# A change to a kernel

A Trainium2 kernel in raw Bass. Each change is traced through the code before it is run; then its result is given, and at the end why.

## The inputs

From the reference program:

~~~python
D_MODEL = 1024
BATCH = 1
SEQ = 1024
DEPTH = 2
N_MEM = 256
D_MAIN = D_MODEL
N_POOL_GROUPS = 4
POOL_WINDOWS = (2, 4, 8, 16)
POOL_GROUP = D_MAIN // N_POOL_GROUPS
FOX_HEADS = 16
FOX_HEAD_DIM = D_MAIN // FOX_HEADS
MEM_HEADS = 4
MEM_HEAD_DIM = 128
D_MEM = MEM_HEADS * MEM_HEAD_DIM
D_MIX = D_MAIN + D_MEM
D_IN = 2 * D_MIX
N_A = DEPTH // 2
N_B = DEPTH - N_A
Q_BLOCK = 128
ALPHA = (2 * DEPTH) ** 0.25
BETA = (8 * DEPTH) ** -0.25
LN_EPS = 1e-5
DEPTH_2 = 1
MIX_WIDTH = D_MODEL
GMLP_WIDTH = MIX_WIDTH // 2
RWKV_WIDTH = MIX_WIDTH - GMLP_WIDTH
HEAD_DIM = 64
GMLP_HEADS = GMLP_WIDTH // HEAD_DIM
RWKV_HEADS = RWKV_WIDTH // HEAD_DIM
CHUNK = 128
DECAY_LORA = 32
ICLR_LORA = 32
GATE_LORA = 96
RWKV_PROJ = 3 * RWKV_WIDTH + DECAY_LORA + ICLR_LORA + GATE_LORA
IN_WIDTH = 2 * GMLP_WIDTH + RWKV_PROJ
N_GROUPS = 4
EXPERTS_PER_GROUP = 8
N_EXPERTS = N_GROUPS * EXPERTS_PER_GROUP
TOP_K = 2
EXPERT_HIDDEN = 512
MOE_BLOCK = 128
RMS_EPS = 1e-6
GN_EPS = 64e-5
def setup_inputs(seed=0):
    out = dict(first_inputs(seed))
    for name, value in second_inputs(seed + 1).items():
        if name != "x":
            out[name + "_2"] = value
    return out
def setup_inputs(seed=0):
    import zlib
    import numpy as np
    out = dict(_drawn_inputs(seed))
    spreads = {}
    factors = {'mem': 2.888,
     'w_mem_kv': 2.747,
     'pool_scale': 3.359,
     'ada_b_2': 4.137,
     'norm1_g_2': 3.245,
     'gmlp_ln_w_2': 8.0,
     'gmlp_ln_b_2': 8.0,
     'gmlp_bs_2': 3.234,
     'rwkv_w2_2': 8.0,
     'rwkv_k_k_2': 21.809,
     'rwkv_k_a_2': 4.827,
     'rwkv_gn_w_2': 8.0,
     'rwkv_gn_b_2': 39.903,
     'norm2_g_2': 3.248,
     'router_group_b_2': 8.0,
     'router_expert_b_2': 25.15}
    for name, (base, spread) in spreads.items():
        noise = np.random.default_rng([zlib.crc32(name.encode()), seed]).standard_normal(out[name].shape)
        drawn = base * np.exp(spread * noise) if base else spread * noise
        out[name] = __import__('jax').numpy.asarray(drawn.astype(out[name].dtype))
    for name, factor in factors.items():
        out[name] = (out[name] * factor).astype(out[name].dtype)
    return out
~~~

## The kernel

This version passes the check below. Parts that the changes do not touch are left out, as marked.

~~~python
import math
from contextlib import ExitStack
import concourse.bass as bass
from concourse import mybir
F32 = mybir.dt.float32
F32R = mybir.dt.float32r
BF16 = mybir.dt.bfloat16
I32 = mybir.dt.int32
U32 = mybir.dt.uint32
ALU = mybir.AluOpType
ACT = mybir.ActivationFunctionType
X = mybir.AxisListType.X
P = 128
D = 1024
S = 1024
NT = S // P
ND = D // P
HALF = 512
# ... lines 19 to 26 left out
MEM_HEADS = 4
MEM_SCALE = 128.0 ** -0.5
NY = ND + MEM_HEADS
# ... lines 30 to 37 left out
        self.banks, self.full, self.free = banks, full, free
# ... lines 39 to 42 left out
        before = self.n - len(self.banks)
        return self.banks[self.at[key] % len(self.banks)], (before if before > 0 else None)
    def next(self):
        before = self.n + 1 - len(self.banks)
# ... lines 47 to 58 left out
class Env:
    def __init__(self, nc, ctx):
        self.nc, self.ctx = nc, ctx
# ... lines 62 to 67 left out
    def run(self, stage, *args, **options):
        self.of_stage = []
        stage(self.nc, self, *args, **options)
        self.nc.clear_and_free_semaphores(self.of_stage)
        self.nc.all_engine_barrier()
        self.of_stage = None
    def sb(self, name, shape, dt=F32, ctx=None, **options):
        return (ctx or self.ctx).enter_context(self.nc.sbuf_tensor(name, shape, dt, **options))
# ... lines 76 to 83 left out
class SplitX:
    def __init__(self, nc, E, name):
        self.nc, self.E = nc, E
        self.hi_set = E.sem(name + "_x_hi_set")
    def round(self, act):
        for d in range(ND):
            self.nc.scalar.copy(self.E.x_hi[:, d, :], self.E.xT[:, d, :]).then_inc(self.hi_set, 1)
    def rest(self, dve):
        E = self.E
# ... lines 93 to 95 left out
class SplitProducts:
    def __init__(self, nc, E, name, st, used):
        self.nc, self.E, self.used = nc, E, used
        self.slots = [E.sb(f"{name}_{i}", [P, ND, P], ctx=st) for i in range(2)]
        self.landed = [E.sem(f"{name}_landed{i}") for i in range(2)]
        self.hi, self.lo = ([E.sb(f"{name}_{x}{i}", [P, ND, P], F32R, ctx=st) for i in range(2)] for x in ("hi", "lo"))
# ... lines 102 to 107 left out
    def split_weights(self, pool, end):
        for n in range(self.ahead, end):
# ... lines 110 to 113 left out
            self.nc.gpsimd.tensor_copy(self.hi[b][:], self.slots[b][:]).then_inc(self.hi_set, 1)
            pool.wait_ge(self.hi_set, n - self.ahead + 1)
            self.nc.gpsimd.tensor_tensor(self.lo[b][:], self.slots[b][:], self.hi[b][:].bitcast(F32), ALU.subtract).then_inc(self.split, 1)
    def project(self, pe, bank, n, hf):
        E, cols = self.E, slice(hf * HALF, (hf + 1) * HALF)
        if n < self.ahead:
            hi, lo = E.w0_hi[n], E.w0_lo[n]
        else:
            pe.wait_ge(self.split, n - self.ahead + 1)
            hi, lo = self.hi[n % 2], self.lo[n % 2]
# ... lines 124 to 128 left out
def stage_constants(nc, E, A):
    with ExitStack() as st:
# ... lines 131 to 136 left out
        turned = Ring(E.banks[0:4], E.sem("turn_full"), E.sem("turn_free"))
        turned2 = Ring(E.banks[4:8], E.sem("turn2_full"), E.sem("turn2_free"))
# ... lines 139 to 142 left out
        with nc.Block() as block:
            @block.sync
            def _(sp):
# ... lines 146 to 151 left out
                wv = A["w_mem_kv"][0].rearrange("(c p) n -> p c n", p=P)
                for i in range(2):
                    sp.dma_start(E.kv_w[i][:], wv[:, :, i * HALF:(i + 1) * HALF]).then_inc(E.kv_landed[i], 16)
# ... lines 155 to 209 left out
def stage_memory_kv(nc, E, A):
    with ExitStack() as st:
        halves, landed = E.kv_w, E.kv_landed
        ring = Ring(E.banks, E.sem("mkv_full"), E.sem("mkv_free"))
        split = SplitX(nc, E, "kv")
        with nc.Block() as block:
# ... lines 216 to 232 left out
            def _(act):
# ... lines 234 to 237 left out
                for m in range(NM):
                    act.wait_ge(ring.full, ring.nth(("v", m)))
                    nc.scalar.copy(E.mv[:, m, :], ring.bank(("v", m))[:])
# ... lines 241 to 247 left out
            def _(pool):
                hi_set = E.sem("w0_first_hi_set")
                for i in range(2):
# ... lines 251 to 253 left out
                    nc.gpsimd.tensor_tensor(E.w0_lo[i], E.w0[i], E.w0_hi[i].bitcast(F32), ALU.subtract)
# ... lines 255 to 257 left out
class MemoryAttention:
    def __init__(self, nc, E, layer, ringA, ringD, st):
        self.nc, self.E, self.ringA, self.ringD = nc, E, ringA, ringD
        n = f"{layer}"
# ... lines 262 to 293 left out
        for hf in range(NH):
# ... lines 295 to 318 left out
    def gate(self, dve, h):
        nc, ring = self.nc, self.ringD
        for hf in range(NH):
            dve.wait_ge(ring.full, ring.nth(("o", h, hf)))
            cols = slice(hf * HALF, (hf + 1) * HALF)
            nc.vector.tensor_tensor(self.E.yT[:, ND + h, cols], ring.bank(("o", h, hf))[:], self.E.yT[:, ND + h, cols], ALU.mult).then_inc(ring.free, 1)
# ... lines 325 to 335 left out
    def evacuate(self, act, h):
        nc, ring = self.nc, self.ringA
        for tp in range(NT // 2):
# ... lines 339 to 341 left out
            nc.scalar.copy(self.probsT[:, :, tp * 2 * P:(tp + 1) * 2 * P],
                           ring.bank(("t", h, tp)).rearrange("p (m n) -> p m n", m=NM)).then_inc(ring.free, 1)
def stage_layer0(nc, E, A):
    with ExitStack() as st:
# ... lines 346 to 352 left out
        ringA = Ring(E.banks[0:4], E.sem("l0A_full"), E.sem("l0A_free"))
        ringD = Ring(E.banks[4:8], E.sem("l0D_full"), E.sem("l0D_free"))
# ... lines 355 to 381 left out
        with nc.Block() as block:
# ... lines 383 to 411 left out
            def _(sp):
# ... lines 413 to 422 left out
                sp.dma_start(E.wo_first[0], wo_rows[:, 0, :]).then_inc(E.wo_first_landed[0], 16)
                sp.wait_ge(ringD.full, ringD.nth(("o", G - 1, NH - 1)))
                sp.dma_start(E.wo_first[1], wo_rows[:, 1, :]).then_inc(E.wo_first_landed[1], 16)
# ... lines 426 to 429 left out
            def _(act):
                def gates(g):
                    for kind, c in (("g", 0), ("g", 1), ("m", 0)):
                        for hf in range(NH):
                            key = (kind, g, c, hf)
                            act.wait_ge(ringA.full, ringA.nth(key))
                            to = E.yT[:, 2 * pool_of[g] + c if kind == "g" else ND + g, :]
# ... lines 437 to 444 left out
            def _(dve):
# ... lines 446 to 450 left out
                def pool_mean(g, c):
# ... lines 452 to 460 left out
                    nc.vector.scalar_tensor_tensor(pm[c][:, PAD:S], before[:, 2 * PAD:PAD + S], 1.0 / window, u[:, 2 * PAD:PAD + S],
                                                   ALU.mult, ALU.subtract)
                    link(dve, nc.vector.tensor_tensor(edge[:], before[:, PAD:2 * PAD], E.icount[:, pool_of[g], :], ALU.mult))
                    link(dve, nc.vector.tensor_tensor(pm[c][:, 0:PAD], edge[:], u[:, PAD:2 * PAD], ALU.subtract))
                    dve.sem_inc(pm_set, 1)
                evacuate_dve(dve, 0)
                for g in range(G):
# ... lines 468 to 476 left out
                    for c in range(2):
                        for hf in range(NH):
# ... lines 479 to 483 left out
                            nc.vector.scalar_tensor_tensor(E.yT[:, k, cols], ringD.bank(key)[:], E.pool_scale[:, k:k + 1],
                                                           E.yT[:, k, cols], ALU.mult, ALU.mult).then_inc(ringD.free, 1)
# ... lines 486 to 488 left out
        self.nc, self.E, self.ring, self.rows_set, self.to, self.scale, self.shift = nc, E, ring, rows_set, to, scale, shift
        self.rows = [E.sb(f"{name}_rows{i}", [P, D], ctx=st) for i in range(2)]
# ... lines 491 to 521 left out
            for k in range(4):
                c = 4 * h + k
                last = nc.scalar.activation(self.to[:, c, t * P:(t + 1) * P], ring.bank(("t", t, h))[:, k * P:(k + 1) * P], ACT.Identity,
                                            bias=self.shift[:, c:c + 1], scale=self.scale[:, c:c + 1])
            last.then_inc(ring.free, 1)
def stage_out(nc, E, A, layer, rows_in, rows_out, modulate=False, whole=NY):
    n = f"{layer}"
# ... lines 529 to 541 stand in the diff
        shift = E.sb("ln_shift" + n, [P, D], ctx=st)
        stats = E.sb("ln_stats" + n, [P, 2, 6], ctx=st)
        mv = E.sb("ln_mv" + n, [P, 2], ctx=st)
        dev = E.sb("ln_dev" + n, [P, 1], ctx=st)
        rstd = E.sb("ln_rstd" + n, [P, 1], ctx=st)
        NX = 2 if SPLIT else 3
        xs = [E.sb(f"x_tile{n}_{i}", [P, D], ctx=st) for i in range(NX)]
# ... lines 549 to 552 left out
        ringD = Ring(E.banks[0:4], E.sem("outD_full" + n), E.sem("outD_free" + n))
        ringA = Ring(E.banks[4:8], E.sem("outA_full" + n), E.sem("outA_free" + n))
        norm = NormTurn(nc, E, "n1", ringA, st, rows_set, E.xT, E.mod[:, ND:2 * ND], E.mod[:, 0:ND]) if modulate else None
        with nc.Block() as block:
            @block.tensor
            def _(pe):
# ... lines 559 to 569 left out
                for t in range(NT):
                    banks = []
                    for hf in range(2):
                        bank, free = ringD.take(("y", t, hf))
                        wait(pe, ringD.free, free)
                        banks.append(bank)
                    by_chunk = [(c, hf) for c in range(NY) for hf in range(2)]
                    by_half = [(c, hf) for hf in range(2) for c in range(NY)]
                    for c, hf in by_chunk if t < NT - 1 else by_half:
                        first, final = c == 0, c == NY - 1
                        if t == 0 and layer == 0 and c < 2:
                            pe.wait_ge(E.wo_first_landed[c], 16)
                        elif t == 0 and c < whole and c % 2 == 0:
                            pe.wait_ge(wo_landed[c // 2], 16)
                        if t == 0 and c >= whole:
                            pe.wait_ge(wo_split, c - whole + 1)
                        if c == whole and hf == 0:
# ... lines 587 to 598 stand in the diff
                        if layer == 1 and t == NT - 1 and c == whole - 1 and hf == 1:
                            last.then_inc(whole_used, 1)
                    if t > 0:
                        turn(t - 1)
                keep_warm(nc, E, pe, ringD, 30 if modulate else 14)
                turn(NT - 1)
                keep_warm(nc, E, pe, ringD, 10)
            @block.sync
            def _(sp):
                def load_x(t):
                    if t >= NX:
                        sp.wait_ge(stored[t % NX], 16 * (t // NX))
                        sp.wait_ge(ringA.full, ringA.nth(("t", t - NX, 1)))
# ... lines 612 to 618 stand in the diff
                    load_x(t)
                for t in range(NT):
                    sp.wait_ge(rows_set, t + 1)
                    sp.dma_start(rows_out[t * P:(t + 1) * P, :], xs[t % NX][:]).then_inc(stored[t % NX], 16)
                    if t >= 1 and t - 1 + NX < NT:
                        load_x(t - 1 + NX)
                if layer == 0:
# ... lines 626 to 635 left out
            def _(pool):
                for t in range(NT if SPLIT else 0):
                    cols = slice(t * P, (t + 1) * P)
                    if t >= 2:
                        pool.wait_ge(ringD.full, ringD.nth(("y", t - 2, 1)))
                    nc.gpsimd.tensor_copy(y_hi[t % 2][:], E.yT[:, whole:NY, cols]).then_inc(y_hi_set, 1)
                    pool.wait_ge(y_hi_set, t + 1)
                    nc.gpsimd.tensor_tensor(E.y_lo[:, whole:NY, cols], E.yT[:, whole:NY, cols], y_hi[t % 2][:].bitcast(F32),
                                            ALU.subtract).then_inc(y_split, 1)
            @block.scalar
            def _(act):
# ... lines 647 to 653 stand in the diff
                        return
                    for h in range(2):
                        act.wait_ge(ringA.full, ringA.nth(("t", t, h)))
                        nc.scalar.copy(E.x_hi[:, 4 * h:4 * h + 4, t * P:(t + 1) * P],
                                       ringA.bank(("t", t, h)).rearrange("p (c n) -> p c n", c=4)).then_inc(x_hi_set, 1)
                for t in range(NT):
                    act.wait_ge(var_set, t + 1)
                    nc.scalar.activation(dev[:], mv[:, 1:2], ACT.Sqrt, bias=E.eps_ln[:]).then_inc(dev_set, 1)
# ... lines 662 to 667 left out
            def _(dve):
                link = Chain(E.dve_chain)
                link.n = E.chain_n
                def rest(t):
                    for h in range(2):
                        to = (slice(0, P), slice(4 * h, 4 * h + 4), slice(t * P, (t + 1) * P))
                        dve.wait_ge(x_hi_set, 2 * t + h + 1)
                        nc.vector.tensor_tensor(E.x_lo[to], ringA.bank(("t", t, h)).rearrange("p (c n) -> p c n", c=4),
# ... lines 676 to 682 stand in the diff
                    dve.wait_ge(x_landed[t % NX], 16 * (t // NX + 1))
                    for hf in range(2):
                        cols = slice(hf * HALF, (hf + 1) * HALF)
                        dve.wait_ge(ringD.full, ringD.nth(("y", t, hf)))
                        nc.vector.scalar_tensor_tensor(xt[:, cols], xt[:, cols], ALPHA, ringD.bank(("y", t, hf))[:],
                                                       ALU.mult, ALU.add).then_inc(ringD.free, 1)
                        dve.wait_ge(ringD.free, ringD.nth(("y", t, hf)))
# ... lines 690 to 693 left out
                    link(dve, nc.vector.scalar_tensor_tensor(xt[:], xt[:], mv[:, 0:1], gain[:], ALU.subtract, ALU.mult))
# ... lines 695 to 702 left out
class Forget:
    def __init__(self, nc, E, A, ring, room, st):
        self.nc, self.E, self.A, self.ring = nc, E, A, ring
        self.z, self.e, self.low, self.one = room
        with ExitStack() as raw:
            self.wf = E.sb("wf", [P, ND, FOX_HEADS], ctx=raw)
        self.wf_lo, self.wf_hi = (E.sb("wf_" + x, [P, ND, FOX_HEADS], F32R, ctx=st) for x in ("lo", "hi"))
        self.landed, self.stored = E.sem("wf_landed"), E.sem("cum_stored")
        self.set = {x: E.sem(f"f_{x}_set") for x in ("hi", "split", "logit", "abs", "exp", "log", "ncum")}
# ... lines 712 to 717 left out
    def split(self, pool):
        nc = self.nc
        pool.wait_ge(self.landed, 16)
        nc.gpsimd.tensor_copy(self.wf_hi[:], self.wf[:]).then_inc(self.set["hi"], 1)
        pool.wait_ge(self.set["hi"], 1)
        nc.gpsimd.tensor_tensor(self.wf_lo[:], self.wf[:], self.wf_hi[:].bitcast(F32), ALU.subtract).then_inc(self.set["split"], 1)
    def logits(self, pe):
        nc, E = self.nc, self.E
        pe.wait_ge(self.set["split"], 1)
        for hf in range(NH):
# ... lines 728 to 745 left out
        for hf in range(NH):
# ... lines 747 to 751 left out
    def sums(self, dve, link):
# ... lines 753 to 755 left out
        link(dve, V.tensor_tensor(self.e, self.e, self.low, ALU.subtract))
        V.tensor_tensor_scan(self.z, self.one, self.e, 0.0, ALU.mult, ALU.add).then_inc(of["ncum"], 1)
def stage_fox(nc, E, A):
    NP = FOX_HEADS // 2
    STEPS = NP * NT
    HQ = 2 * P
    with ExitStack() as st:
        land = E.sb("w1_land", [P, ND, P], ctx=st)
        w_hi, w_lo = E.w1_hi, E.w1_lo
# ... lines 765 to 772 left out
        pT_hi, pT_lo = ([E.sb(f"fox_pT_{x}{j}", [P, NT, HQ], F32R, ctx=st) for j in range(2)] for x in ("hi", "lo"))
        y_lo = E.sb("fox_y_lo", [P, HQ], ctx=st)
# ... lines 775 to 779 left out
        ringT = Ring(E.banks[4:6], E.sem("foxT_full"), E.sem("foxT_free"))
        ringP = Ring(E.banks[6:7], E.sem("foxP_full"), E.sem("foxP_free"))
        y_bank, y_full, y_free = E.banks[7], E.sem("foxY_full"), E.sem("foxY_free")
# ... lines 783 to 822 left out
        with nc.Block() as block:
            @block.tensor
            def _(pe):
                def project(k, d0, d1):
# ... lines 827 to 833 left out
                    hi, lo = w_hi[m % 2], w_lo[m % 2]
                    for d in range(d0, d1):
                        nc.tensor.matmul(bank[:], hi[:, d, :], E.x_hi[:, d, cols], start=(d == 0), stop=False)
                        nc.tensor.matmul(bank[:], hi[:, d, :], E.x_lo[:, d, cols], start=False, stop=False)
# ... lines 838 to 904 left out
            def _(sp):
# ... lines 906 to 921 left out
                for i in range(6):
                    sp.dma_start(E.wo1[:, 2 * i:2 * i + 2, :], wo_rows[:, 2 * i:2 * i + 2, :]).then_inc(E.wo1_landed[i], 16)
            @block.gpsimd
            def _(pool):
                nc.gpsimd.tensor_copy(ident[:], E.ident[:]).then_inc(mask_set, 1)
                nc.gpsimd.tensor_copy(causal[:], E.causal[:]).then_inc(mask_set, 1)
                for m in range(FIRST, len(loads)):
# ... lines 929 to 931 left out
                    nc.gpsimd.tensor_copy(w_hi[b][:], land[:]).then_inc(w_hi_set, 1)
                    pool.wait_ge(w_hi_set, m - FIRST + 1)
                    nc.gpsimd.tensor_tensor(w_lo[b][:], land[:], w_hi[b][:].bitcast(F32), ALU.subtract).then_inc(w_split, 1)
            @block.scalar
            def _(act):
                def evacuate_piece(k):
# ... lines 938 to 942 left out
                    elif kind == "k":
                        ins = nc.scalar.copy(kT[:, cols], bank[:])
                    elif kind == "v":
                        ins = nc.scalar.copy(vT[:], bank[:])
# ... lines 947 to 951 left out
                def turned_halves(n, j):
                    i = n % NT
                    half = slice((i % 2) * P, (i % 2 + 1) * P)
                    for s0, s1 in groups(i):
                        act.wait_ge(ringT.full, ringT.nth(("t", n, j, s0)))
                        nc.scalar.copy(pT_hi[j][:, s0:s1, half], ringT.bank(("t", n, j, s0))[:, 0:(s1 - s0) * P].rearrange("p (s n) -> p s n", n=P)).then_inc(turned_hi, 1)
                for k in range(FIRST):
                    evacuate_piece(k)
                for n in range(STEPS + 1):
# ... lines 961 to 968 left out
                    if values_of(n):
# ... lines 970 to 973 left out
                        nc.scalar.copy(y_lo[64:P, :], y_bank[0:64, HQ:2 * HQ]).then_inc(y_lo_set, 1)
                    if n == STEPS:
                        break
                    if v_half(n):
                        c, hf = v_half(n)
                        act.wait_ge(ringT.full, ringT.nth(("tv", c, hf)))
                        nc.scalar.copy(v[:, 4 * hf:4 * hf + 4, 0:4:3, :], ringT.bank(("tv", c, hf)).rearrange("p (t j n) -> p t j n", t=4, j=2)).then_inc(v_hi_set, 1)
# ... lines 981 to 985 left out
            def _(dve):
# ... lines 987 to 1006 left out
                def turned_rest(n, j):
# ... lines 1008 to 1010 left out
                    for k, (s0, s1) in enumerate(groups(i)):
                        dve.wait_ge(turned_hi, done + k + 1)
                        V.tensor_tensor(pT_lo[j][:, s0:s1, half], ringT.bank(("t", n, j, s0))[:, 0:(s1 - s0) * P].rearrange("p (s n) -> p s n", n=P),
                                        pT_hi[j][:, s0:s1, half].bitcast(F32), ALU.subtract).then_inc(ringT.free, 1)
                        dve.wait_ge(ringT.free, ringT.nth(("t", n, j, s0)))
                        dve.sem_inc(turned, 1)
                def gated(c, hf):
# ... lines 1018 to 1020 left out
                    V.tensor_tensor(E.yT[:, c, cols], E.yT[:, c, cols], gate[hf][:], ALU.mult).then_inc(y_set, 1)
                for n in range(STEPS + 1):
# ... lines 1023 to 1027 left out
                    if values_of(n):
# ... lines 1029 to 1032 left out
                        V.tensor_tensor(E.yT[64:P, c, cols], y_bank[64:P, HQ:2 * HQ], y_lo[64:P, :], ALU.add).then_inc(y_free, 1)
                    if n == STEPS:
                        break
                    if v_half(n):
# ... lines 1037 to 1039 left out
                        V.tensor_tensor(tiles[:, :, 1:3, :], ringT.bank(("tv", c, hf)).rearrange("p (t j n) -> p t j n", t=4, j=2),
                                        tiles[:, :, 0:4:3, :].bitcast(F32), ALU.subtract).then_inc(ringT.free, 1)
# ... lines 1042 to 1049 left out
def stage_memory_and_gates(nc, E, A, layer):
    n = f"{layer}"
    with ExitStack() as st:
        NW = 4
# ... lines 1054 to 1056 left out
        w_hi = E.w1_hi
# ... lines 1058 to 1060 left out
        ringA = Ring(E.banks[0:4], E.sem("mA_full"), E.sem("mA_free"))
        ringD = Ring(E.banks[4:8], E.sem("mD_full"), E.sem("mD_free"))
# ... lines 1063 to 1078 left out
        with nc.Block() as block:
            @block.tensor
            def _(pe):
# ... lines 1082 to 1094 left out
                def project(h):
                    for k, kind in enumerate("qm"):
                        m = KV + 2 * h + k
                        pe.wait_ge(w_split, m - KV + 1)
                        hi, lo = w_hi[m % 2], w_lo[m % NW]
# ... lines 1100 to 1173 left out
            def _(pool):
                forget.split(pool)
                for m in range(KV, len(order + ahead)):
# ... lines 1177 to 1180 left out
                    nc.gpsimd.tensor_copy(w_hi[m % 2][:], w[m % NW][:]).then_inc(w_hi_set, 1)
                    pool.wait_ge(w_hi_set, k + 1)
                    nc.gpsimd.tensor_tensor(w_lo[m % NW][:], w[m % NW][:], w_hi[m % 2][:].bitcast(F32), ALU.subtract).then_inc(w_split, 1)
            @block.scalar
            def _(act):
                def gate(h):
                    for hf in range(NH):
                        act.wait_ge(ringA.full, ringA.nth(("m", h, hf)))
                        nc.scalar.activation(E.yT[:, ND + h, hf * HALF:(hf + 1) * HALF], ringA.bank(("m", h, hf))[:], ACT.Silu).then_inc(ringA.free, 1)
                for m, (kind, h) in enumerate(order[0:KV]):
# ... lines 1191 to 1194 left out
                    if kind == "k":
                        nc.scalar.copy(E.mkT[:, h, :], bank[:, 0:N_MEM]).then_inc(ringA.free, 1)
                    else:
                        nc.scalar.copy(E.mv[:, :, h * P:(h + 1) * P], bank[:, 0:NM * P].rearrange("p (m n) -> p m n", m=NM)).then_inc(ringA.free, 1)
# ... lines 1199 to 1253 left out
class Modulation:
# ... lines 1255 to 1260 left out
        self.nc, self.E, self.A, self.ring = nc, E, A, ring
# ... lines 1262 to 1267 left out
        self.rows = [E.sb(f"gate_rows{i}", [P, HALF], ctx=st) for i in range(2)]
# ... lines 1269 to 1272 left out
        A, gain = self.A, self.gain
# ... lines 1274 to 1278 left out
        for hf in range(2):
            g0 = self.GATES[2 * i + hf] * HALF
            sp.dma_start(self.rows[hf][:], self.A["ada_b_2"][0:1, g0:g0 + HALF].broadcast_to([P, HALF])).then_inc(self.b_landed[hf], 16)
    def load(self, sp, m):
# ... lines 1283 to 1285 left out
        wv = self.A["ada_w_2"][0].rearrange("(c p) n -> p c n", p=P)
        sp.dma_start(self.w[half][:], wv[:, half * self.HD_:(half + 1) * self.HD_, g * HALF:(g + 1) * HALF]).then_inc(self.landed[half], 16)
    def store(self, sp, i):
        for hf in range(2):
# ... lines 1290 to 1315 left out
        nc, E, part = self.nc, self.E, self.sum[g % self.SUMS]
# ... lines 1317 to 1326 left out
        V, E, ring = self.nc.vector, self.E, self.ring
# ... lines 1328 to 1338 left out
        V, E, ring = self.nc.vector, self.E, self.ring
# ... lines 1340 to 1343 left out
def stage_rwkv_pairs(nc, E, A):
    with ExitStack() as st:
        NW = 3
# ... lines 1347 to 1351 left out
        cols = E.sb("rwkv_cols", [P, 12 + 4 * 6], ctx=st)
# ... lines 1353 to 1384 left out
        ringA = Ring(E.banks[0:4], E.sem("rwA_full"), E.sem("rwA_free"))
        ringD = Ring(E.banks[4:8], E.sem("rwD_full"), E.sem("rwD_free"))
# ... lines 1387 to 1424 left out
        with nc.Block() as block:
            @block.tensor
            def _(pe):
# ... lines 1428 to 1492 left out
                def a_part(c):
                    aT, bT, kT, rT = at, bt, k, r[c % 2]
                    for name, left, right in (("ab", bT, aT), ("X", aT, bT), ("ak", kT, aT), ("rb", bT, rT), ("rk", kT, rT)):
                        banks = [take(ringD, (name, c, j)) for j in range(2)]
# ... lines 1497 to 1707 left out
            def _(act):
# ... lines 1709 to 1711 left out
                def lora():
                    for i, (_, n) in enumerate(LORAS):
                        for hf in range(NH):
# ... lines 1715 to 1717 left out
                            nc.scalar.copy(z[0:n, 1 + hf * HALF:1 + (hf + 1) * HALF], bank[0:n, :]).then_inc(ringA.free, 1)
# ... lines 1719 to 1722 left out
                def proj(c, kind):
                    m = 3 * c + KIND.index(kind)
                    for hf in range(NH):
# ... lines 1726 to 1728 left out
                        nc.scalar.copy(z[:, 1 + hf * HALF:1 + (hf + 1) * HALF], bank[:]).then_inc(ringA.free, 1)
# ... lines 1730 to 1754 left out
                def turn(c):
                    for x in "vkba":
                        for hf in range(NH):
# ... lines 1758 to 1760 left out
                            if x == "a":
# ... lines 1762 to 1764 left out
                                nc.scalar.copy(to, bank.rearrange("p (t j n) -> p t j n", t=4, j=2)).then_inc(ringA.free, 1)
                            else:
                                nc.scalar.copy(tok[x][:, 4 * hf:4 * hf + 4, :], bank.rearrange("p (t n) -> p t n", t=4)).then_inc(ringA.free, 1)
                    bank = got(("bonus", c))
                    nc.scalar.copy(E.bonus[:, :, 2 * c:2 * c + 2], bank[:, 0:2 * NT].rearrange("p (t j) -> p t j", t=NT)).then_inc(ringA.free, 1)
                turns = iter(units)
                def fill_(*at_):
                    for _ in range(fill.get(at_, 0)):
# ... lines 1773 to 1777 left out
                        nc.scalar.copy(uv_rows[n % 2][:], bank[:, 0:UVW]).then_inc(ringA.free, 1)
# ... lines 1779 to 1781 left out
                def av(c):
                    for j in range(2):
                        bank = got(("AV", c, j))
                        nc.scalar.copy(aAV[:, j, :, HD:2 * HD], bank.rearrange("p (t n) -> p t n", t=NT)).then_inc(ringA.free, 1)
                def level(c, m):
                    for j in range(2):
# ... lines 1788 to 1791 left out
                        nc.scalar.copy(T1[:, j, :], bank[:]).then_inc(ringA.free, 1)
                def tail(c):
                    for j in range(2):
                        if j == 1:
                            fill_("GH", c)
                        for th in range(2):
                            bank = got(("GH", c, j, th))
                            nc.scalar.copy(GH[:, j, 4 * th:4 * th + 4, :], bank.rearrange("p (t n) -> p t n", t=4)).then_inc(ringA.free, 1)
                    fill_("N", c)
                    for th in range(2):
                        bank = got(("Yi", c, th))
                        nc.scalar.copy(Yi[:, 4 * th:4 * th + 4, :], bank.rearrange("p (t n) -> p t n", t=4)).then_inc(ringA.free, 1)
# ... lines 1804 to 1809 left out
            def _(dve):
# ... lines 1811 to 1831 left out
                def small_(c):
# ... lines 1833 to 1845 left out
                    V.tensor_tensor(lw[:], cl[:], lw[:], ALU.subtract).then_inc(S_["cc"], 1)
# ... lines 1847 to 1940 left out
def stage_mix(nc, E, A, rows_in, rows_out, normed_out, y_slots):
# ... lines 1942 to 1944 left out
    with ExitStack() as st:
        sb = lambda name, shape, dt=F32: E.sb(name, shape, dt, ctx=st)
# ... lines 1947 to 1949 left out
        wo_hi_set, wo_split = E.sem("mix_wo_hi_set"), E.sem("mix_wo_split")
# ... lines 1951 to 1964 left out
        yT_hi, yT_lo = ([sb(f"y2T_{x}{i}", [P, ND, P], F32R) for i in range(2)] for x in ("hi", "lo"))
# ... lines 1966 to 1980 left out
        sems = {x: E.sem("mix_" + x) for x in ("tril", "var", "dev", "vn", "T", "ya", "yb", "s2", "sq", "yc", "dev8", "rows", "uv_used", "y_hi")}
        ringA = Ring(E.banks[0:2], E.sem("mixA_full"), E.sem("mixA_free"))
        ringO = Ring(E.banks[2:4], E.sem("mixO_full"), E.sem("mixO_free"))
        ringD = Ring(E.banks[4:8], E.sem("mixD_full"), E.sem("mixD_free"))
# ... lines 1985 to 1991 left out
        with nc.Block() as block:
            @block.tensor
            def _(pe):
# ... lines 1995 to 2040 left out
                def out(t, hf, part):
                    if not 0 <= t < NT:
                        return
                    if part == 0:
                        pe.wait_ge(ringA.free, ringA.nth(("yT", t, 1)))
                        take(ringO, ("o", t, hf))
                    if t == 0 and hf == 0:
                        pe.wait_ge(wo_split, (part + 1) * ND // 2)
# ... lines 2049 to 2069 left out
                for t in range(NT + 5):
# ... lines 2071 to 2096 left out
                    if 4 <= t <= NT + 3:
                        if t <= NT + 1:
                            pe.wait_ge(ringA.free, ringA.nth(("yT", t - 2, 1)))
# ... lines 2100 to 2131 left out
                    sp.wait_ge(sems["rows"], t + 1)
# ... lines 2133 to 2185 left out
            def _(act):
# ... lines 2187 to 2202 left out
                for h in range(2):
                    nc.scalar.copy(wsT[:, 4 * h:4 * h + 4, :], got(("ws", h)).rearrange("p (h n) -> p h n", h=4)).then_inc(ringA.free, 1)
                for t in range(NT + 5):
                    if 4 <= t <= NT + 3:
                        norm.square(act, xs[(t - 4) % NX][:], t - 4)
                    if 2 <= t <= NT + 1:
                        for h in range(2):
# ... lines 2210 to 2212 left out
                            nc.scalar.copy(yT_hi[(t - 2) % 2][:, 4 * h:4 * h + 4, :], bank.rearrange("p (c n) -> p c n", c=4)).then_inc(sems["y_hi"], 1)
# ... lines 2214 to 2226 left out
                    if t == 2:
                        act.wait_ge(w_landed["o"], 16)
                        for d in range(ND):
                            nc.scalar.copy(w_o_hi[:, d, :], w_o[:, d, :]).then_inc(wo_hi_set, 1)
            @block.vector
            def _(dve):
# ... lines 2233 to 2271 left out
                def gmlp_rows(t):
                    if t >= 2:
                        dve.wait_ge(ringA.full, ringA.nth(("yT", t - 2, 1)))
# ... lines 2275 to 2280 left out
                def rwkv_rows(t):
# ... lines 2282 to 2290 left out
                    V.tensor_tensor(heads(yr), heads(yr), each(s1[:], H), ALU.subtract).then_inc(sems["yc"], 1)
# ... lines 2292 to 2306 left out
                def turned_lo(t):
                    for h in range(2):
                        c4 = slice(4 * h, 4 * h + 4)
                        dve.wait_ge(sems["y_hi"], 2 * t + h + 1)
                        V.tensor_tensor(yT_lo[t % 2][:, c4, :], ringA.bank(("yT", t, h)).rearrange("p (c n) -> p c n", c=4),
                                        yT_hi[t % 2][:, c4, :].bitcast(F32), ALU.subtract).then_inc(ringA.free, 1)
# ... lines 2313 to 2328 left out
                        ins.then_inc(sems["rows"], 1)
                def weight_rests(part):
                    for d in range(part * ND // 2, (part + 1) * ND // 2):
                        dve.wait_ge(wo_hi_set, d + 1)
                        V.tensor_tensor(w_o_lo[:, d, :], w_o[:, d, :], w_o_hi[:, d, :].bitcast(F32), ALU.subtract).then_inc(wo_split, 1)
# ... lines 2334 to 2376 left out
SPLIT_PIECES = ("g0", "g1", "u0", "u1", "d0", "d1")
def stage_experts(nc, E, A, normed, x_rows, y_slots):
    NR = N_GROUPS + EXPERTS
    with ExitStack() as st:
        sb = lambda name, shape, dt=F32: E.sb(name, shape, dt, ctx=st)
# ... lines 2382 to 2392 left out
        before = sb("before", [P, P])
# ... lines 2394 to 2397 left out
        PIECE = ND * EH // 2
# ... lines 2399 to 2402 left out
        w_hi, w_lo = ({x: sb(f"{h}_{x}", [P, PIECE], F32R) for x in SPLIT_PIECES} for h in ("hi", "lo"))
# ... lines 2404 to 2456 left out
        with nc.Block() as block:
# ... lines 2458 to 2522 left out
                    sp.sem_inc(O["through"], 1)
# ... lines 2524 to 2662 left out
            def _(act):
                act.wait_ge(R["gsub"], 1)
                nc.scalar.activation(gexp[:], gexp[:], ACT.Exp).then_inc(R["gexp"], 1)
                nc.scalar.copy(ones_r, E.ones[:]).then_inc(R["masks"], 1)
                act.wait_ge(R["consts"], 2)
                nc.scalar.copy(before_r, before[:]).then_inc(R["masks"], 1)
# ... lines 2669 to 2671 left out
                def hi(x, b):
# ... lines 2673 to 2677 left out
                    nc.scalar.copy(w_hi[x][:], land[x][:]).then_inc(hi_set[x], 1)
                def hi_x(b, s):
                    act.wait_ge(M["xm_set"], b + 1)
                    nc.scalar.copy(x_hi[s][:], xm[s][:]).then_inc(M["x_hi_set"], 1)
# ... lines 2682 to 2684 left out
                nc.scalar.copy(x_hi[0][:, 0:4, :], xm[0][:, 0:4, :]).then_inc(R["xh0"], 1)
# ... lines 2686 to 2691 left out
                nc.scalar.copy(x_hi[0][:, 4:8, :], xm[0][:, 4:8, :]).then_inc(M["x_hi_set"], 1)
# ... lines 2693 to 2701 left out
                def step(b, s):
# ... lines 2703 to 2716 left out
                    nc.scalar.copy(h_hi[:], hT_b.rearrange("p (c n) -> p c n", n=P)).then_inc(M["h_hi_set"], 1)
                blocks_in_turn(act, step)
                filled = blocks_filled(act)
                def further(j):
                    for n, x in enumerate(SPLIT_PIECES):
                        act.wait_ge(landed[x], j * 16 + 16 * (LOOPED + 1))
                        nc.scalar.copy(w_hi[x][:], land[x][:]).then_inc(O["hi_set"], 1)
                    act.wait_ge(O["xm_set"], j + 1)
                    nc.scalar.copy(x_hi[0][:], xm[0][:]).then_inc(O["x_hi_set"], 1)
# ... lines 2726 to 2728 left out
                    nc.scalar.copy(h_hi[:], hT_b.rearrange("p (c n) -> p c n", n=P)).then_inc(O["h_hi_set"], 1)
                further_blocks(act, filled, lambda: act.wait_ge(M["down_full"], 2 * LOOPED), further)
            @block.vector
            def _(dve):
# ... lines 2733 to 2740 left out
                def lo(x, b):
                    dve.wait_ge(hi_set[x], b + 1)
                    V.tensor_tensor(w_lo[x][:], land[x][:], w_hi[x][:].bitcast(F32), ALU.subtract).then_inc(lo_set[x], 1)
                def first_max(values, marks, one, n, top, first):
# ... lines 2745 to 2747 left out
                    link(dve, V.tensor_reduce(first[:], marks, X, ALU.min))
                    link(dve, V.tensor_tensor(one, over_t(iota_j[:, 0:n], n), each(first[:], n), ALU.is_equal))
                link(dve, V.tensor_reduce(best[:], gl, X, ALU.max))
                V.tensor_tensor(gexp[:], gl, each(best[:], N_GROUPS), ALU.subtract).then_inc(R["gsub"], 1)
# ... lines 2752 to 2759 left out
                V.tensor_tensor(sexp[:], sel[:], each(best[:], PER_GROUP), ALU.subtract).then_inc(R["ssub"], 1)
# ... lines 2761 to 2784 left out
                link(dve, V.tensor_tensor(over_at[:], upto[:], nover[:], ALU.subtract))
# ... lines 2786 to 2813 left out
                def lo_x(m, b, s):
                    dve.wait_ge(m["x_hi_set"], b + 1)
                    V.tensor_tensor(x_lo[s][:], xm[s][:], x_hi[s][:].bitcast(F32), ALU.subtract).then_inc(m["x_lo_set"], 1)
                def lo_h(m, b):
                    dve.wait_ge(m["h_hi_set"], b + 1)
                    V.tensor_tensor(h_lo[:], hT_b.rearrange("p (c n) -> p c n", n=P), h_hi[:].bitcast(F32), ALU.subtract).then_inc(m["h_lo_set"], 1)
# ... lines 2820 to 2829 left out
                V.tensor_tensor(x_lo[0][:, 0:4, :], xm[0][:, 0:4, :], x_hi[0][:, 0:4, :].bitcast(F32), ALU.subtract).then_inc(R["xl0"], 1)
                dve.wait_ge(M["x_hi_set"], 1)
                V.tensor_tensor(x_lo[0][:, 4:8, :], xm[0][:, 4:8, :], x_hi[0][:, 4:8, :].bitcast(F32), ALU.subtract).then_inc(M["x_lo_set"], 1)
# ... lines 2833 to 2871 left out
                def further(j):
                    for n, x in enumerate(SPLIT_PIECES):
                        dve.wait_ge(O["hi_set"], j * len(SPLIT_PIECES) + n + 1)
                        V.tensor_tensor(w_lo[x][:], land[x][:], w_hi[x][:].bitcast(F32), ALU.subtract).then_inc(O["lo_set"], 1)
# ... lines 2876 to 2884 left out
def stage_combine(nc, E, A, y_slots):
    with ExitStack() as st:
        sb = lambda name, shape, dt=F32: E.sb(name, shape, dt, ctx=st)
# ... lines 2888 to 2895 left out
        with nc.Block() as block:
# ... lines 2897 to 2909 left out
            def _(pe):
                right = slice(HALF, D)
                def rows(t):
                    pe.wait_ge(E.cx_landed[t], 16)
                    nc.tensor.matmul(E.banks[t][:], E.ident[:], x[t][:, right], start=True, stop=False)
                rows(0)
                rows(1)
                for t in range(NT):
                    pe.wait_ge(diag_set0, t + 1)
                    pe.wait_ge(y_in[0][t], 16)
                    nc.tensor.matmul(E.banks[t][:], diag[0][t][:], y[0][t][:, right], start=False, stop=False)
                    pe.wait_ge(diag_set1, t + 1)
                    pe.wait_ge(y_in[1][t], 16)
                    nc.tensor.matmul(E.banks[t][:], diag[1][t][:], y[1][t][:, right], start=False, stop=True).then_inc(half_summed, 1)
# ... lines 2924 to 2926 left out
            def _(act):
                for t in range(NT):
                    nc.scalar.activation(diag[0][t][:], E.ident[:], ACT.Copy, scale=E.weight[0][:, t:t + 1]).then_inc(diag_set0, 1)
                for t in range(NT):
# ... lines 2931 to 2934 left out
                    nc.scalar.activation(sq[:, HALF:D], E.banks[t][:], ACT.Square, accum_out=ss1[:, b]).then_inc(ss_set, 1)
# ... lines 2936 to 2940 left out
            def _(dve):
# ... lines 2942 to 2947 left out
                for t in range(NT + 1):
# ... lines 2949 to 2955 left out
                    if t >= 1:
# ... lines 2957 to 2960 left out
                        V.scalar_tensor_tensor(x[t - 1][:, HALF:D], E.banks[t - 1][:], inv[:, b], gain[:, HALF:D], ALU.mult, ALU.mult).then_inc(ready, 1)
                E.chain_n = link.n
def build_program(nc, A):
    with ExitStack() as ctx:
        E = Env(nc, ctx)
        E.psum = ctx.enter_context(nc.psum_tensor("psum", [P, 8 * HALF], F32))
        E.banks = [E.psum[:, i * HALF:(i + 1) * HALF] for i in range(8)]
        E.dve_chain = E.sem("dve_chain")
        E.chain_n = 0
        E.kv_landed = [E.sem(f"mkv_landed{i}") for i in range(2)]
        E.out_stored = E.sem("out_stored")
        E.w0_landed = [E.sem(f"w0_first_landed{i}") for i in range(2)]
        E.wo_first_landed = [E.sem(f"wo_first_landed{i}") for i in range(2)]
        E.wo1_landed = [E.sem(f"wo1_ahead_landed{i}") for i in range(6)]
        E.w_lora_landed = E.sem("w_lora_ahead_landed")
        E.cx_landed = [E.sem(f"cx_landed{t}") for t in range(NT)]
        E.gain_landed = E.sem("final_gain_landed")
        E.w1_landed = [E.sem(f"w1_landed{i}") for i in range(2)]
        E.ncum_rows = nc.dram_tensor("ncum_rows", (FOX_HEADS, S), F32, kind="Internal").ap()
        x1_rows = nc.dram_tensor("x1_rows", (S, D), F32, kind="Internal").ap()
# ... lines 2981 to 2984 left out
        x0_rows = A["x"].rearrange("o t d -> (o t) d")
        E.ident = E.sb("ident", [P, P])
        E.ones = E.sb("ones", [P, P])
        E.eps_ln = E.sb("eps_ln", [P, 1])
        E.eps_rms = E.sb("eps_rms", [P, 1])
        E.eps_gn = E.sb("eps_gn", [P, 1])
        E.mod = E.sb("mod", [P, 6 * ND])
        E.mod_rows = E.sb("mod_rows", [P, 2 * ND])
        E.mod_dram = nc.dram_tensor("mod_by_row", (2, D), F32, kind="Internal").ap()
        E.causal = E.sb("causal", [P, P])
        E.icount = E.sb("icount", [P, len(POOL_WINDOWS), PAD])
        E.pool_scale = E.sb("pool_scale", [P, ND])
        E.b_forget = E.sb("b_forget_col", [FOX_HEADS, 1])
        E.gates = nc.dram_tensor("gate_rows_dram", (P, 2 * D), F32, kind="Internal").ap()
        E.v_dram, E.yi_dram = (nc.dram_tensor(x, (P, NT, RW), F32, kind="Internal").ap() for x in ("v_rows", "yi_rows"))
        E.uv_dram = nc.dram_tensor("uv_rows_dram", (P, NT, 2 * GW), F32, kind="Internal").ap()
        E.mt_dram, E.n_dram, E.qt_dram = (nc.dram_tensor(x, (P, NPAIR * S), F32, kind="Internal").ap() for x in ("mt", "n", "qt"))
        E.n_small, E.n_masks = 11, 1
        far = lambda name, st: E.sb(name, [P, ND, S], ctx=st, side="right")
        halves = lambda name, st: [E.sb(name + n, [P, ND, S], F32R, ctx=st) for n in ("_hi", "_lo")]
        with ExitStack() as later:
            E.sb("logits_place", [P, NT, N_GROUPS + EXPERTS], ctx=later)
            E.w_lora = E.sb("w_lora", [P, ND, 2 * LORA + GATE_LORA], ctx=later)
        with ExitStack() as first:
            with ExitStack() as whole:
                E.yT = E.sb("yT", [P, NY, S], ctx=whole)
            E.y_lo = E.sb("yT_lo", [P, NY, S], F32R, ctx=first)
            block_of = lambda tile, c: tile[:, c, :].rearrange("p (d n) -> p d n", d=ND)
            E.w0, E.w0_lo = ([block_of(tile, i) for i in range(2)] for tile in (E.yT, E.y_lo))
            E.w0_hi = [block_of(E.y_lo, 2 + i) for i in range(2)]
            with ExitStack() as memory:
# ... lines 3016 to 3018 left out
                E.wo_first = [tile[:].rearrange("p a n -> p (a n)") for tile in (E.mkT, E.mv)]
                with ExitStack() as whole:
                    E.xT = far("x0T", whole)
                    kv = ExitStack()
                    E.kv_w = [E.sb(f"mkv_w{i}", [P, ND, HALF], ctx=kv, side="right") for i in range(2)]
                    E.run(stage_constants, A)
                    split = ExitStack()
                    E.x_hi, E.x_lo = halves("x0", split)
                    E.run(stage_memory_kv, A)
                    kv.close()
                with split:
                    E.run(stage_layer0, A)
                with ExitStack() as raw:
                    far("hT_place", raw)
                    E.wo1 = E.sb("wo1", [P, NY, D], ctx=raw, side="right")
                split = ExitStack()
                E.x_hi, E.x_lo = (E.sb("x1" + n, [P, ND, S], F32R, ctx=split, side="right") for n in ("_hi", "_lo"))
# ... lines 3036 to 3042 stand in the diff
                E.run(stage_fox, A)
            modulated = ExitStack()
            E.xT = far("hT", modulated)
            E.run(stage_out, A, 1, x1_rows, x2_rows, modulate=True, whole=2)
        E.logits = E.sb("logits", [P, NT, N_GROUPS + EXPERTS])
        with ExitStack() as second:
            E.sb("w_lora_kept", [P, ND, 2 * LORA + GATE_LORA], ctx=second)
# ... lines 3050 to 3056 left out
            E.run(stage_rwkv_pairs, A)
            modulated.close()
            E.run(stage_mix, A, x2_rows, x3_rows, n3_rows, y_slots)
        with ExitStack() as third:
            E.slot = [E.sb(f"slot{k}", [P, NT], I32, ctx=third) for k in range(TOP_K)]
            E.weight = [E.sb(f"weight{k}", [P, NT], ctx=third) for k in range(TOP_K)]
            with ExitStack() as later:
                E.cx = [E.sb(f"cx{t}", [P, D], ctx=later) for t in range(NT)]
                E.final_gain = E.sb("final_gain", [P, D], ctx=later)
            E.run(stage_experts, A, n3_rows, x3_rows, y_slots)
            E.run(stage_combine, A, y_slots)
# ... lines 3068 to 3074 left out
    arrays, A = {}, {}
# ... lines 3076 to 3086 left out
        A[name] = nc.dram_tensor(f"in_{name}", a.shape, _mybir.dt.from_np(a.dtype), kind="ExternalInput").ap()
# ... lines 3088 to 3091 left out
~~~

## The check

Each version is built for the chip and then run in the instruction-level simulator with its race detector on. The run must end, and the outputs must be finite and agree with the reference within bounds. A version can fail by a data race, a semaphore race, a deadlock, NaN or inf, wrong values, a read of memory that it has not written, or a refusal by the build. The simulator fills memory that was never written with NaN and refuses most reads of bytes that still belong to an earlier tile. The race detector takes semaphore waits and drains, with what follows from them, as order. Queue order serves between TensorE's matmuls and transposes, except in the row-tile case below; on another engine it does not order a compute instruction's write after an earlier compute instruction's read, whatever the distance. It also counts as data races, when nothing orders them, two engines on one PSUM bank and 32-partition quadrant, reads included; two matmuls from different row tiles of one tiling mode into one bank and quadrant; and two Pool instructions in which different Q7 cores both read or both write the same 16 partitions, the cores being counted from each operand's start partition. A wait on an engine's compute instruction covers its earlier compute instructions. Most reads of SBUF or PSUM bytes last written under another tensor's name are refused, padding included.

## Change 1, to the kernel above

~~~diff
--- before.py
+++ after.py
@@ -529,13 +529,24 @@
     with ExitStack() as st:
         SPLIT = NY - whole
         if layer == 0:
-            wo = E.sb("wo0", [P, NY, D], ctx=st)
+            AHEAD = len(E.wo_first)
+            with ExitStack() as raw:
+                wo0 = E.sb("wo0", [P, NY - AHEAD, D], ctx=raw)
+            E.sb("wo0_place", [P, whole - AHEAD, D], ctx=st)
+            wo_lo0 = E.sb("wo_lo0", [P, SPLIT, D], F32R, ctx=st)
             wo_landed = [None] + [E.sem(f"wo_landed{n}_{i}") for i in range(1, 6)]
+            wo = E.wo_first + [wo0[:, c, :] for c in range(NY - AHEAD)]
+            wo_hi0 = E.sb("wo_hi0", [P, SPLIT, D], F32R, ctx=st)
+            wo_hi = [wo_hi0[:, i, :] for i in range(SPLIT)]
+            wo_lo = [wo_lo0[:, i, :] for i in range(SPLIT)]
         else:
-            wo, wo_landed = E.wo1, E.wo1_landed
-            wo_lo = E.sb("wo_lo1", [P, NY, D], F32R, ctx=st, side="right")
+            wo_landed = E.wo1_landed
+            wo_lo1 = E.sb("wo_lo1", [P, NY, D], F32R, ctx=st, side="right")
+            wo_hi1 = E.sb("wo_hi1", [P, SPLIT, D], F32R, ctx=st)
+            wo = [E.wo1[:, c, :] for c in range(NY)]
+            wo_hi = [wo_hi1[:, i, :] for i in range(SPLIT)]
+            wo_lo = [wo_lo1[:, whole + i, :] for i in range(SPLIT)]
         if SPLIT:
-            wo_hi = E.sb("wo_hi" + n, [P, SPLIT, D], F32R, ctx=st)
             y_hi = [E.sb(f"y_hi{n}_{i}", [P, SPLIT, P], F32R, ctx=st) for i in range(2)]
         wo_hi_set, wo_split, y_hi_set, y_split = (E.sem(x + n) for x in ("wo_hi_set", "wo_split", "y_hi_set", "y_split"))
         gain = E.sb("ln_gain" + n, [P, D], ctx=st)
@@ -587,12 +598,11 @@
                             pe.wait_ge(y_split, t + 1)
                         cols = slice(hf * HALF, (hf + 1) * HALF)
                         if c < whole:
-                            rows = E.wo_first[c][:, cols] if layer == 0 and c < 2 else wo[:, c, cols]
-                            last = nc.tensor.matmul(banks[hf][:], E.yT[:, c, t * P:(t + 1) * P], rows, start=first, stop=final)
+                            last = nc.tensor.matmul(banks[hf][:], E.yT[:, c, t * P:(t + 1) * P], wo[c][:, cols], start=first, stop=final)
                         else:
-                            hi, w_hi = y_hi[t % 2][:, c - whole, :], wo_hi[:, c - whole, cols]
+                            hi, w_hi = y_hi[t % 2][:, c - whole, :], wo_hi[c - whole][:, cols]
                             nc.tensor.matmul(banks[hf][:], hi, w_hi, start=first, stop=False)
-                            nc.tensor.matmul(banks[hf][:], hi, wo_lo[:, c, cols], start=False, stop=False)
+                            nc.tensor.matmul(banks[hf][:], hi, wo_lo[c - whole][:, cols], start=False, stop=False)
                             last = nc.tensor.matmul(banks[hf][:], E.y_lo[:, c, t * P:(t + 1) * P], w_hi, start=False, stop=final)
                         if final:
                             last.then_inc(ringD.full, 1)
@@ -612,7 +622,7 @@
                     sp.dma_start(xs[t % NX][:], rows_in[t * P:(t + 1) * P, :]).then_inc(x_landed[t % NX], 16)
                 wv = A["w_out"][layer].rearrange("(c p) n -> p c n", p=P)
                 for i in range(1, 6 if layer == 0 else 0):
-                    sp.dma_start(wo[:, 2 * i:2 * i + 2, :], wv[:, 2 * i:2 * i + 2, :]).then_inc(wo_landed[i], 16)
+                    sp.dma_start(wo0[:, 2 * i - AHEAD:2 * i - AHEAD + 2, :], wv[:, 2 * i:2 * i + 2, :]).then_inc(wo_landed[i], 16)
                 sp.dma_start(gain[:], A["ln_g"][layer:layer + 1, :].broadcast_to([P, D])).then_inc(ln_landed, 16)
                 sp.dma_start(shift[:], A["ln_b"][layer:layer + 1, :].broadcast_to([P, D])).then_inc(ln_landed, 16)
                 for t in range(NX):
@@ -647,7 +657,7 @@
                 for c in range(whole, NY):
                     if c % 2 == 0 or c == whole:
                         act.wait_ge(wo_landed[c // 2], 16)
-                    nc.scalar.copy(wo_hi[:, c - whole, :], wo[:, c, :]).then_inc(wo_hi_set, 1)
+                    nc.scalar.copy(wo_hi[c - whole], wo[c]).then_inc(wo_hi_set, 1)
                 def evacuate(t):
                     if modulate:
                         norm.evacuate(act, t)
@@ -676,7 +686,7 @@
                                                 E.x_hi[to].bitcast(F32), ALU.subtract).then_inc(ringA.free, 1)
                 for c in range(whole, NY):
                     dve.wait_ge(wo_hi_set, c - whole + 1)
-                    nc.vector.tensor_tensor(wo_lo[:, c, :], wo[:, c, :], wo_hi[:, c - whole, :].bitcast(F32), ALU.subtract).then_inc(wo_split, 1)
+                    nc.vector.tensor_tensor(wo_lo[c - whole], wo[c], wo_hi[c - whole].bitcast(F32), ALU.subtract).then_inc(wo_split, 1)
                 dve.wait_ge(ln_landed, 32)
                 for t in range(NT):
                     xt = xs[t % NX]
@@ -3036,7 +3046,7 @@
                 with ExitStack() as raw:
                     E.w1 = [E.sb(f"w1_{i}", [P, ND, P], ctx=raw, side="right") for i in range(2)]
                 E.w1_lo = [E.sb(f"w1_lo{i}", [P, ND, P], F32R, ctx=split, side="right") for i in range(2)]
-                E.run(stage_out, A, 0, x0_rows, x1_rows)
+                E.run(stage_out, A, 0, x0_rows, x1_rows, whole=10)
                 E.w1_hi = [E.sb(f"w1_hi{i}", [P, ND, P], F32R, ctx=split, side="right") for i in range(2)]
                 E.run(stage_memory_and_gates, A, 1)
             with split:
~~~

### Trace

1. The hunks in order.
 - Allocation, layer 0: `wo0` becomes [P, 10, D] in a stack closed at once. `wo0_place` [P, 8, D], `wo_lo0` [P, 2, D] F32R and `wo_hi0` [P, 2, D] F32R follow.
 - Allocation, layer 1: `wo_lo1` and `wo_hi1` keep their shapes. `wo`, `wo_hi`, `wo_lo` become lists of [P, D] views.
 - PE: operands are indexed through the lists.
 - SP: the destination chunk is shifted by AHEAD = 2.
 - ACT and DVE: the split loops use the lists.
 - Build: layer 0 runs with `whole=10`, so SPLIT = 2 and NX = 2.

2. Layout. Is `wo_lo0` over the right chunks? One row of D fp32 is 4096 bytes. `wo0` takes 40960 bytes from some base B. After its close, `wo0_place` takes B to B+32768 and `wo_lo0` takes B+32768 to B+40960, which is `wo0[:, 8:10, :]`. `wo_hi0` starts at B+40960, clear of `wo0`. So only chunks 8 and 9 are aliased, provided the stack gives the same base again, as the `E.yT`/`E.y_lo` pair also needs.

3. Space. Before: `wo0` 49152 bytes and three x tiles of 4096. After: 40960 + 8192 = 49152, two `y_hi` of 2·128·4 = 1024 each, and two x tiles. The net change is +2048 − 4096 = −2048. The stage shrinks on the left and adds nothing on the right.

4. Index mapping. `wo = E.wo_first + [wo0[:, c, :] ...]` gives wo[0], wo[1] = the first tiles, wo[2] = `wo0[:, 0]`, wo[9] = `wo0[:, 7]`, wo[10] = `wo0[:, 8]`, wo[11] = `wo0[:, 9]`. The load for i=1 writes `wo0[:, 0:2]` from wv chunks 2 and 3; i=3 writes 4:6 from 6 and 7; i=5 writes 8:10 from 10 and 11. Source and list agree. There are 12 entries, and each `wo_first` view is flattened to [P, 1024], so `[:, cols]` is legal for both halves.

5. Weight split. ACT runs c=10 and 11. At c=10, `c % 2 == 0` holds and it waits `wo_landed[5]` for 16, which covers both chunks. DVE waits `wo_hi_set` for 1, then writes `wo_lo[0]` from `wo[10]`, the same bytes. Could ACT still be reading them? The count of 1 comes from the completed copy of c=10. While DVE overwrites chunk 8, ACT reads chunk 9, disjoint. The DMA write is ordered before the DVE write through ACT's wait. Element k is written from element k of inputs of equal shape and 4-byte size, so the in-place form has no shifted overlap. Both SBUF inputs start at partition 0, so the quadrants agree.

6. Names. `wo[10]` is read under `wo0`, last written by the `wo0` DMA. PE reads `wo_lo[c - whole]` under `wo_lo0` after DVE wrote it. Does anything read `wo[10]` under `wo0` after that? PE takes `wo[c]` only for `c < whole`, and both ACT and DVE reads precede the write. `wo0_place` is never written or read.

7. PE waits at t=0. c=0 and 1 wait `E.wo_first_landed`; c=2, 4, 6, 8 wait `wo_landed[1..4]`; c=10 and 11 wait `wo_split` for 1 and 2. DVE raises it exactly twice. `wo_landed[0]` is None, but c=0 goes to the first branch. In layer 0 all matmuls of c≥10 use F32R on both sides: `y_hi`, `wo_hi0`, `wo_lo0`, `E.y_lo`. The accumulation opens at c=0 and closes on the third matmul of c=11 with `stop=final`, so `ringD.full` still rises once per half.

8. The activations now split in layer 0. Where does `E.y_lo` lie? `E.yT` is allocated in `whole`, closed, and `E.y_lo` takes the same place. Pool writes `y_hi[t % 2]` from `E.yT[:, 10:12, cols]`, waits `y_hi_set` for t+1, then writes `E.y_lo[:, 10:12, cols]` over the same bytes. The wait closes the first instruction's read and the `y_hi` read-after-write. Cores agree since all operands start at partition 0. PE waits `y_split` for t+1 at c=10, hf=0. In the last row block `by_half` puts (10, 0) before (10, 1), so the wait of 8 still comes first. Chunks 0 to 9 are read as `E.yT` and are untouched by Pool.

9. Slot reuse of `y_hi`. At t=2 Pool waits `ringD.full` at ("y", 0, 1), whose increment is on the last matmul of c=11, hf=1. All earlier reads of slot 0 are issued before it, and the Trainium skill's TensorE page states matmuls complete in program order. At t=7 the wait names ("y", 5, 1), still a `by_chunk` block. This holds for each trip.

10. Bytes of y chunks 10 and 11 afterwards. In the next stage `E.yT[:, ND + h, ...]` is written by the Silu activation before `gate` reads it, so the `y_lo` name is replaced first. Stage barriers separate the stages. `E.w0_lo` and `E.w0_hi` sit in chunks 0 to 3 and were consumed earlier.

11. NX = 2 with `modulate` False: can it deadlock? SP at t=1 waits `rows_set` for 2, stores, then `load_x(2)` waits `stored[0]` for 16 and `ringA.full` at ("t", 0, 1). PE runs turn(0) after the matmuls of t=1, which need banks 2 and 3 of `ringD` and Pool's `y_split` for 2. DVE at t=2 waits `x_landed[0]` for 32. turn(0) does not need DVE's t=2. For t=5: `load_x(5)` needs turn(3), after matmuls of t=4, which need DVE's release of t=2; turn(3) reuses the `ringA` banks of t=1, released by rest(1). The last is `load_x(7)` at SP trip t=6. No cycle shows; the positions of `rest` and `evacuate` in the loops, and the layer-0 tail of SP, are left out.

12. Layer 1. `wo_lo[c - whole]` is `wo_lo1[:, c]`, `wo_hi1` has the old shape, and `wo[c]` is `E.wo1[:, c, :]`. All equal to before. The SP weight loop is empty there, so the missing name `wo0` is not evaluated.

13. Values. The three-product split drops only lo·lo for two of twelve chunks. That is far smaller than a dropped or doubled term would be, though later expert routing is sensitive to it.

14. Weighing. No fault was found in the printed lines. The riskiest new access is DVE's overwrite of `wo0[:, 8:10]` through `wo_lo0`, closed by `dve.wait_ge(wo_hi_set, c - whole + 1)`. Second is the two-tile x rotation in layer 0, partly unseen. The forecast is a pass.

Verdict before the run: it passes the check (chance of passing: 88 in 100).

### Result

The version passed the check. It also gave the right result on a Trainium2 chip.

## Why change 1 passed

A near version failed with a data race:

~~~text
RaceCondition: Single-core race (core 0)
WRITE(yT_lo) without proper synchronization with prior op READ(yT) which is PE instruction #1426, but this WRITE is only synchronized with PE instructions through #1424.
Prior Instruction I-2596 :  PE Matmult wait:S[wo_first_landed0]>=16 out=[dt.float32@psum_set+512:[[4096, 128], [1, 512]]] in=[dt.float32@mkT_set+512:[[1024, 128], [1, 512]], dt.float32@yT_set:[[12288, 128], [1, 128]]] start_tensor_calc=True stop_tensor_calc=False tile_size=(128, 128) tile_position=(0, 0) 
[cut]
~~~

From that version to this one:

~~~diff
--- before.py
+++ after.py
@@ -537,5 +537,6 @@
             wo_landed = [None] + [E.sem(f"wo_landed{n}_{i}") for i in range(1, 6)]
             wo = E.wo_first + [wo0[:, c, :] for c in range(NY - AHEAD)]
-            wo_hi = [E.y_lo[:, i, :] for i in range(SPLIT)]
+            wo_hi0 = E.sb("wo_hi0", [P, SPLIT, D], F32R, ctx=st)
+            wo_hi = [wo_hi0[:, i, :] for i in range(SPLIT)]
             wo_lo = [wo_lo0[:, i, :] for i in range(SPLIT)]
         else:
@@ -3046,5 +3047,5 @@
                     E.w1 = [E.sb(f"w1_{i}", [P, ND, P], ctx=raw, side="right") for i in range(2)]
                 E.w1_lo = [E.sb(f"w1_lo{i}", [P, ND, P], F32R, ctx=split, side="right") for i in range(2)]
-                E.run(stage_out, A, 0, x0_rows, x1_rows, whole=6)
+                E.run(stage_out, A, 0, x0_rows, x1_rows, whole=10)
                 E.w1_hi = [E.sb(f"w1_hi{i}", [P, ND, P], F32R, ctx=split, side="right") for i in range(2)]
                 E.run(stage_memory_and_gates, A, 1)
~~~

The easiest place to break this change is the home of `wo_hi`. `E.y_lo` shares bytes with `E.yT`, and PE reads chunks `c < whole` of `E.yT` as activations in all eight row blocks.

This version gives the rounded weights their own tile, `wo_hi0 = E.sb("wo_hi0", [P, SPLIT, D], F32R, ctx=st)`, so `nc.scalar.copy(wo_hi[c - whole], wo[c])` touches no activation. In `E.y_lo` only Pool writes, in chunks 10 and 11. PE reads those only as `E.y_lo`, after `y_split`.

The near version had `wo_hi = [E.y_lo[:, i, :] for i in range(SPLIT)]` with `whole=6`. Six rounded weights went into chunks 0 to 5, which PE was still reading. The message names a write of `yT_lo` against the PE read of `yT` at offset 0, a matmul that waits for `wo_first_landed0`. The writer is not named. It is likely ACT's copy, whose printed waits cover only weight landing; Pool writes only chunks 6 and up there.

`whole=10` alone would not separate them: `E.y_lo` chunks 0 and 1 would still lie over `E.yT` chunks 0 and 1 (not run).

The deciding rule, from the check and the message, is that a write over bytes another engine reads needs a wait that covers the read. The aliasing comes from the code.

The trace in hindsight. The forecast was right. Steps 2, 5 and 8 decided it: `wo_hi0` starts past `wo0`, the `wo_lo0` overlay is written only after the ACT copy, and Pool's writes stay in the two chunks that PE no longer reads as `E.yT`. The trace ranked the `wo_lo0` overlay as riskiest, while the near run broke at the home of `wo_hi`, which step 2 had closed. Step 2 rested on the stack giving the same base again, and step 11 on left-out loop positions and the SP tail; the simulator pass settles both for that run, and the chip gave the right result. The sensitivity doubt of step 13 is settled for the tested inputs.

To carry over. When a buffer for split weights is placed in memory that aliases an activation tile, list which chunks other engines still read under the old name, through the last row block, and find a wait on those reads before the first write.
